# A change to a kernel

A Trainium2 kernel in raw Bass. Each change is traced through the code before it is run; then its result is given, and at the end why.

## The inputs

From the reference program:

~~~python
D_MODEL = 1024
BATCH = 1
SEQ = 256
DEPTH = 2
D_MIX = D_MODEL
N_MIXERS = 4
GROUP_W = D_MIX // N_MIXERS
MLA_HEADS = 4
MLA_V = GROUP_W // MLA_HEADS
MLA_NOPE = MLA_V
MLA_ROPE = MLA_NOPE // 2
MLA_Q_RANK = D_MODEL // 4
MLA_KV_RANK = D_MODEL // 8
ROPE_THETA = 10000.0
MAX_START = 4096
CONV_CH = GROUP_W
CONV_K = 3
GMLP_GROUPS = 4
GMLP_CHUNK = 128
NSA_HEADS = 4
NSA_DH = GROUP_W // NSA_HEADS
CMP_LEN = 32
CMP_STRIDE = 16
CMP_HIDDEN = 4 * NSA_DH
SEL_LEN = 64
N_SELECT = 16
WINDOW = 512
Q_BLOCK = 128
FORCE_SCORE = 1e4
D_FF = 7 * D_MODEL // 2
N_EXPERTS = 8
TOP_K = 2
EPS = 1e-6
NEG = -1e30
IN_SIZES = (MLA_Q_RANK, MLA_KV_RANK, MLA_ROPE,
            CONV_CH, CONV_CH, CONV_CH,
            GROUP_W, GROUP_W,
            NSA_HEADS * NSA_DH,
            NSA_DH, NSA_DH, NSA_DH, NSA_DH, NSA_DH, NSA_DH,
            NSA_HEADS * 3)
D_IN = sum(IN_SIZES)
kernel_name = 'hybrid_mla_conv_gmlp_nsa_moe'
~~~

The reference program's inputs, by name, type and shape:

~~~text
x: float32 [1, 256, 1024]
positions: int32 [1, 256]
attn_norm: float32 [2, 1024]
w_in: float32 [2, 1024, 2348]
mla_q_norm: float32 [2, 256]
mla_w_uq: float32 [2, 256, 384]
mla_kv_norm: float32 [2, 128]
mla_w_ukv: float32 [2, 128, 512]
conv_w: float32 [2, 3, 256]
gmlp_ln: float32 [2, 256]
gmlp_w_s: float32 [2, 4, 128, 128]
gmlp_b_s: float32 [2, 4, 128]
nsa_pe_k: float32 [2, 32, 64]
nsa_w1_k: float32 [2, 2048, 256]
nsa_w2_k: float32 [2, 256, 64]
nsa_pe_v: float32 [2, 32, 64]
nsa_w1_v: float32 [2, 2048, 256]
nsa_w2_v: float32 [2, 256, 64]
group_norm: float32 [2, 4, 256]
w_o: float32 [2, 1024, 1024]
ffn_norm: float32 [2, 1024]
dense_w_gate: float32 [1, 1024, 3584]
dense_w_up: float32 [1, 1024, 3584]
dense_w_down: float32 [1, 3584, 1024]
moe_router: float32 [1, 1024, 8]
moe_w_gate: float32 [1, 8, 1024, 3584]
moe_w_up: float32 [1, 8, 1024, 3584]
moe_w_down: float32 [1, 8, 3584, 1024]
final_norm: float32 [1024]
~~~

## The kernel

This version passes the check below. Parts that the changes do not touch are left out, as marked.

~~~python
from contextlib import ExitStack
import concourse.bass as bass
from concourse import mybir
ALU = mybir.AluOpType
ACT = mybir.ActivationFunctionType
F32 = mybir.dt.float32
F32R = mybir.dt.float32r
I32 = mybir.dt.int32
AX_X = mybir.AxisListType.X
# ... lines 10 to 16 stand in the diff
DH = 64
CMP_STRIDE, CMP_LEN = 16, 32
# ... lines 19 to 22 left out
W = 512
RING = 3
PARTS = 3
def hybrid_trunk(nc, x, positions, rope_inv, attn_norm, w_in, mla_q_norm, mla_w_uq, mla_kv_norm, mla_w_ukv,
# ... lines 27 to 29 left out
    _, SEQ, D = x.shape
    L = attn_norm.shape[0]
    NB = SEQ // P
    KT = D // P
# ... lines 34 to 36 left out
    E = moe_w_gate.shape[1]
# ... lines 38 to 47 left out
    NIN = len(IN_CHUNKS)
    MIX = NIN + 4
    assert MIX % RING == 0
    ORDER = [(0, 0, 0), (0, 0, 1), (1, 0, 0), (1, 0, 1)]
# ... lines 52 to 54 left out
    PIECES = len(ORDER)
# ... lines 56 to 62 left out
    SLOTS, FEW = P, P // 2
# ... lines 64 to 76 left out
    STEP_CHUNK = [MOE_CHUNKS[c] for _, c in STEPS]
    STEP_NARROW = [NARROW[a] for a, _ in STEPS]
    assert [a for a, c in STEPS if c == MC - 1] == list(range(E))
    MOE_ORDER = []
# ... lines 81 to 105 left out
    row_at, rows = {}, 0
    for name, n in (("attn", L * KT), ("ffn", L * KT), ("q", L * QR // P), ("kv", L * KVR // P),
                    ("group", L * KT), ("bs", L * 4), ("pe_k", L * 16), ("pe_v", L * 16)):
        row_at[name] = rows
        rows += n
    assert rows <= P
    with ExitStack() as ctx:
        def sb(name, shape, dt=F32):
            return ctx.enter_context(nc.sbuf_tensor(name, shape, dt))
        def sem(name):
            return ctx.enter_context(nc.semaphore(name))
        bank = [ctx.enter_context(nc.psum_tensor(f"bank{i}", [P, W], F32)) for i in range(8)]
        with nc.sbuf_tensor("ring_l", [P, RING, KT * W], F32R) as ring_l:
            pass
        ring = sb("ring", [P, RING, KT * W])
        with nc.sbuf_tensor("more", [P, KT * W // 2], F32) as more:
            pass
        with nc.sbuf_tensor("more_l", [P, KT * W // 2], F32R) as more_l:
# ... lines 124 to 126 left out
        with nc.sbuf_tensor("most", [P, 2, KT * W // 2], F32) as most:
            pass
        with nc.sbuf_tensor("most_l", [P, 2, KT * W // 2], F32R) as most_l:
# ... lines 130 to 142 left out
        with nc.sbuf_tensor("mask_r", [P, 3, P], F32R) as mask_r:
# ... lines 144 to 165 left out
        part_h = sb("part_h", [P, PARTS, KT * W // 2], F32R)
        with nc.sbuf_tensor("part_in", [P, PARTS, KT * W // 2], F32) as part_in:
# ... lines 168 to 174 left out
        with nc.sbuf_tensor("fetch_3", [P, D], F32) as fetch_3:
# ... lines 176 to 180 left out
        with nc.sbuf_tensor("first", [P, 2, 2 * W], F32R) as first:
            pass
        xs = sb("xs", [P, NB, D])
        with nc.sbuf_tensor("pxh", [P, KT, SEQ], F32R) as pxh:
            pass
        xT = sb("xT", [P, KT, SEQ])
# ... lines 187 to 189 left out
        cols = sb("cols", [P, P])
        ident = sb("ident", [P, P])
        amask = sb("amask", [P, P])
        tri = sb("tri", [P, P])
        ones = sb("ones", [P, P])
# ... lines 195 to 197 left out
        iota_s = sb("iota_s", [P, P])
# ... lines 199 to 209 left out
        w_r = sb("w_r", [P, KT, E])
        bn = sb("bn", [P, NB, 6])
        mv = sb("mv", [P, NB, 2])
        fold = sb("fold", [P, 16])
        with nc.sbuf_tensor("fetch_2", [P, D], F32) as fetch_2:
# ... lines 215 to 227 left out
        gsig = sb("gsig", [P, NB, HEADS * 3])
        coef = sb("coef", [P, 3, NB * HEADS])
# ... lines 230 to 241 stand in the diff
        cnt = sb("cnt", [P, 2])
        total = sb("total", [P, E])
        okey = sb("okey", [P, 2, E])
        rank_key = sb("rank_key", [P, E])
        rank_at = sb("rank_at", [P, E])
        row_at_rank = sb("row_at_rank", [P, E])
        rank_cmp = sb("rank_cmp", [P, E, E])
        rank_hot = sb("rank_hot", [P, E, E])
        row_base = sb("row_base", [P, E])
        rank = sb("rank", [P, E])
        place = sb("place", [P, E])
        cap = sb("cap", [P, E])
        stays = sb("stays", [P, E])
        order_f = sb("order_f", [P, E])
        order_i = sb("order_i", [P, E], I32)
# ... lines 257 to 260 left out
        pick = sb("pick", [P, 3 * NB, E])
        col = sb("col", [P, 3 * NB])
# ... lines 263 to 268 stand in the diff
        kgate = sb("kgate", [P, 2, NB])
        krow_f = sb("krow_f", [P, 2, NB])
        krow = sb("krow", [P, 2, NB], mybir.dt.uint32)
        parked = nc.dram_tensor("parked", [rows_before(E - 1), D], F32).ap()
        fetched = [xT[:, 0:KT // 2, :].rearrange("p k t -> p (k t)"), xT[:, KT // 2:, :].rearrange("p k t -> p (k t)"),
# ... lines 274 to 279 left out
        s_hi = sem("high_part_ready")
# ... lines 281 to 298 left out
        s_chain = sem("vector_chain")
        s_achain = sem("scalar_chain")
        s_pchain = sem("pool_chain")
        s_ms = sem("mean_square_ready")
        s_rs = sem("rms_scale_ready")
        s_xs = sem("rows_scaled")
# ... lines 305 to 307 left out
        s_hb = sem("residual_block_ready")
        s_hms = sem("block_mean_square")
        s_hrs = sem("block_scale")
        s_yg = sem("gmlp_out")
        s_ym = sem("mla_out")
        s_xp = sem("rows_turned_in_psum")
        s_xTa = sem("turned_by_scalar")
        s_xTv = sem("turned_by_vector")
# ... lines 316 to 372 left out
        s_sg = sem("silu_ready")
        s_hid = sem("hidden_ready")
# ... lines 375 to 381 stand in the diff
        s_over = sem("crowded_experts_known")
        s_rk = sem("ranks_in_psum")
        s_gm = sem("slot_matrices_ready")
        s_col = sem("expert_columns")
# ... lines 386 to 394 left out
        m_sg = sem("moe_silu_ready")
        m_hid = sem("moe_hidden_ready")
# ... lines 397 to 402 stand in the diff
        m_xl = sem("moe_rows_low")
        m_ggp = sem("moe_gates_turned")
# ... lines 405 to 412 left out
        m_ord = sem("expert_order_known")
        def columns(name, i):
            c = row_at[name] + i
            return cols[:, c:c + 1]
# ... lines 417 to 486 left out
        def gather_bank(e, r):
            return bank[6 + r if e == 0 else 7 if e == 1 else 1 + 2 * r]
# ... lines 489 to 524 left out
        XB = KT // 2
        FFN_BANK = (3, 4, 5, 6)
        block = ctx.enter_context(nc.Block())
        @block.sync
        def _(sp):
# ... lines 530 to 584 left out
            def load_experts():
                expert = [0] * E
                for j, (part, m, i) in enumerate(MOE_ORDER):
# ... lines 588 to 604 left out
                    if part < 2:
                        k = KT * W // 2 // n
                        src = w[i * k * P:(i + 1) * k * P, c:c + n]
                    else:
                        k = 2
                        src = w[c + i * k * P:c + (i + 1) * k * P, :]
# ... lines 611 to 618 left out
            for dst, src in row_loads[1::2]:
                sp.dma_start(dst, src).then_inc(s_rows, 16)
# ... lines 621 to 630 left out
            for b in range(NB):
                sp.wait_ge(s_y, 2 * L + b + 1)
                sp.dma_start(out[0, b * P:(b + 1) * P, :], xs[:, b, :]).then_inc(s_out, 16)
            sp.wait_ge(s_out, 16 * NB)
        @block.gpsimd
        def _(pool):
            pc_n = [0]
            def link(ins):
                pc_n[0] += 1
                ins.then_inc(s_pchain, 1)
                pool.wait_ge(s_pchain, pc_n[0])
# ... lines 642 to 648 stand in the diff
            pool.wait_ge(s_zero, 1)
            link(pool.iota(iota_i[:, :], [[1, P]], base=0, channel_multiplier=0))
# ... lines 651 to 653 left out
            link(pool.affine_select(out=amask[:, :], in_=amask[:, :], compare_op=ALU.is_ge, fill=NEG,
# ... lines 655 to 672 left out
            pool.tensor_copy(iota_s[:, :], iota_i[:, :]).then_inc(s_const, 1)
# ... lines 674 to 713 left out
        def _(pe):
            def mm(o, lhsT, rhs, start, stop):
                return nc.tensor.matmul(o, lhsT, rhs, start=start, stop=stop)
# ... lines 717 to 982 left out
            def ffn(f, blocks, c=0, g=0):
# ... lines 984 to 989 left out
                def piece(j):
# ... lines 991 to 1008 left out
                    else:
                        if hh == 0:
                            pe.wait_ge(s_hTl, c * FS + (n + 1))
                        for b in range(blocks):
                            for k in range(2):
                                for side in range(2):
                                    ks = slice(k * D + side * W, k * D + (side + 1) * W)
                                    xs_ = slice((2 * hh + k) * P, (2 * hh + k + 1) * P)
                                    last = product3(bank[4 + 2 * b + side][:, :], hTh[:, b, xs_], hTl[:, b, xs_],
# ... lines 1018 to 1020 left out
                for j in range(PIECES - 2):
                    piece(j)
                    part, n, hh = ORDER[j]
# ... lines 1024 to 1028 left out
            def gather(n):
                pe.wait_ge(s_gm, n + 1)
                for k in range(KT):
                    for b in range(NB):
                        last = mm(bank[6 + k // 4][:, (k % 4) * P:(k % 4 + 1) * P], xs[:, b, k * P:(k + 1) * P],
                                  gm[:, b, :], b == 0, b == NB - 1)
                last.then_inc(s_xep, 1)
            def turn_gates(n):
                for b in range(NB):
                    last = turn(bank[3][:, b * P:(b + 1) * P], gg[:, b, :])
                last.then_inc(s_ggp, 1)
            pe.wait_ge(s_ident, 1)
            for l in range(L):
# ... lines 1042 to 1047 left out
                mix(l)
                attend(l)
# ... lines 1050 to 1071 stand in the diff
                    for half in range(2):
                        last = mm(bank[6 - 2 * b + half][:, :], ggT[:, b, :], ye[:, half * W:(half + 1) * W],
# ... lines 1074 to 1083 stand in the diff
                    for k in range(KT):
                        for b in range(NB):
                            last = mm(gather_bank(e, 0)[:, k * FEW:(k + 1) * FEW], xs[:, b, k * P:(k + 1) * P],
                                      gm[:, b, 0:FEW], b == 0, b == NB - 1)
                    last.then_inc(m_xep, 1)
                    return
                for k in range(KT // 2):
                    for b in range(NB):
                        kk_ = KT // 2 * r + k
                        last = mm(gather_bank(e, r)[:, k * P:(k + 1) * P], xs[:, b, kk_ * P:(kk_ + 1) * P],
# ... lines 1094 to 1100 stand in the diff
            def scatter_last(r):
                if r == 0:
# ... lines 1103 to 1105 left out
                mm(bank[4 + r][:, :], ggT[:, b, :], ye[:, half * W:(half + 1) * W], True, True).then_inc(m_ysp, 1)
            def turn_moe(m, half):
# ... lines 1108 to 1113 left out
                for k in range(STEP_CHUNK[m][1] // (2 * P) if STEP_NARROW[m] else 4):
                    last = turn(bank[6][:, k * P:(k + 1) * P], hid[:, half, k * P:(k + 1) * P])
                last.then_inc(m_hT, 1)
            def narrow_piece(j):
                part, m, i = MOE_ORDER[j]
                (e, chunk), n = STEPS[m], STEP_CHUNK[m][1]
                wide = n // 2
                w = MOE_IN[j % MOE_SLOTS]
                if part < 2:
                    ks = KT * W // 2 // n
# ... lines 1124 to 1130 left out
                    for k in range(ks):
                        for t in range(2):
                            kk_, at_ = i * ks + k, k * n + t * wide
                            last = mm(bank[2 * part][t * FEW:(t + 1) * FEW, 0:wide], xn[:, kk_, :],
                                      w[:, at_:at_ + wide], kk_ == 0, kk_ == KT - 1)
                else:
# ... lines 1137 to 1141 left out
                    for k in range(2):
                        for side in range(2):
                            kk_, at_ = 2 * i + k, k * D + side * W
                            t, c = divmod(kk_, wide // P)
                            last = mm(bank[7][side * FEW:(side + 1) * FEW, :],
                                      hTn[:, c * P + t * FEW:c * P + (t + 1) * FEW], w[:, at_:at_ + W],
                                      chunk == 0 and kk_ == 0, chunk == MC - 1 and kk_ == n // P - 1)
                last.then_inc(s_used, 1)
            def moe_piece(j):
                part, m, i = MOE_ORDER[j]
# ... lines 1152 to 1157 left out
                pe.wait_ge(s_lo, PIECES + WIDE_N[j] + 1)
                wh, wl = part_h[:, WIDE_N[j] % PARTS, :], MOE_LOW[j % MOE_SLOTS]
# ... lines 1160 to 1166 stand in the diff
                                if NARROW[g]:
                                    pe.wait_ge(m_xe, rounds_before(g + 1))
                                else:
                                    pe.wait_ge(m_xl, rounds_before(g + 1, low=True))
                        if m == GATES_STEP + 1:
                            pe.wait_ge(m_ggT, 1)
# ... lines 1173 to 1178 stand in the diff
                            last = product3(bank[2 * part + half][:, :], xh[:, kk_, cs], xl[:, kk_, cs],
                                            wh[:, at_:at_ + W], wl[:, at_:at_ + W], kk_ == 0, kk_ == KT - 1)
                else:
                    if i % 2 == 0:
                        pe.wait_ge(m_hTl, turns_before(m, low=True) + i // 2 + 1)
                    if i == 0 and chunk == 0:
                        past(pe, m_ye, outs_before(e))
                    for side in range(2):
                        for k in range(2):
                            kk_, at_ = 2 * i + k, k * D + side * W
                            hs_ = slice((kk_ % 4) * P, (kk_ % 4 + 1) * P)
                            last = product3(bank[4 + side][:, :], hTh[:, kk_ // 4, hs_], hTl[:, kk_ // 4, hs_],
                                            wh[:, at_:at_ + W], wl[:, at_:at_ + W],
                                            chunk == 0 and kk_ == 0, chunk == MC - 1 and kk_ == n // P - 1)
                last.then_inc(s_used, 1)
# ... lines 1194 to 1218 left out
        def _(act):
            act.wait_ge(s_vz, 1)
            for dst, src in row_loads[0::2]:
                act.dma_start(dst, src).then_inc(s_rows, 16)
            def copy(dst, src, scale=1.0):
                return nc.scalar.activation(dst, src, ACT.Copy, scale=scale)
            sq = [0]
            def square(src, scale, total):
                if sq[0]:
                    act.wait_ge(s_achain, sq[0])
                sq[0] += 1
                nc.scalar.activation(junk[:, 0:src.shape[-1]], src, ACT.Square, scale=scale,
                                     accum_out=total).then_inc(s_achain, 1)
            def squares_done(signal):
                act.wait_ge(s_achain, sq[0])
                act.sem_inc(signal, 1)
            def mean_squares():
# ... lines 1236 to 1246 stand in the diff
                copy(part_h[:, j % PARTS, :], piece_in[j % (2 * RING)]).then_inc(s_hi, 1)
            def split_moe(j):
                n = WIDE_N[j]
                moe_landed(act, j)
                act.wait_ge(s_used, PIECES + (WIDE_J[n - PARTS] if n >= PARTS else n - PARTS) + 1)
                copy(part_h[:, n % PARTS, :], MOE_IN[j % MOE_SLOTS]).then_inc(s_hi, 1)
            def in_high(l, p):
# ... lines 1254 to 1263 left out
                elif l and not hh:
                    act.wait_ge(s_used, PIECES)
# ... lines 1266 to 1286 left out
            for l in range(L):
# ... lines 1288 to 1408 left out
                squares_done(s_gms)
                for j in AHEAD[0]:
                    if l:
# ... lines 1412 to 1432 stand in the diff
                            past(act, s_hid, c * FS + n)
                            if blocks == 2:
                                act.wait_ge(s_hrs, NB)
                            for b in range(blocks):
                                i = nc.scalar.activation(sg[:, b, :], bank[b][:, :], ACT.Silu,
                                                         scale=rs[:, b:b + 1] if blocks == 2 else 1.0)
# ... lines 1439 to 1448 left out
            act.wait_ge(s_lm, 1)
            nc.scalar.activation(gd[:, 1, :], gd[:, 0, :], ACT.Exp).then_inc(s_le, 1)
            def rows_from(m):
                act.wait_ge(s_used, m * PIECES + (E + 2) * PIECES)
# ... lines 1453 to 1463 left out
            def rows_high(e, r):
# ... lines 1465 to 1471 left out
                for k in range(KT // 2):
                    kk_ = KT // 2 * r + k
# ... lines 1474 to 1530 left out
            act.wait_ge(s_h, 2 * L)
            mean_squares()
        @block.vector
        def _(dve):
            ch = [0]
            def link(ins):
                ch[0] += 1
                ins.then_inc(s_chain, 1)
                dve.wait_ge(s_chain, ch[0])
            def tt(o, a, b, op):
                return nc.vector.tensor_tensor(o, a, b, op)
            def ts(o, a, s1, s2, op0, op1=None):
                if op1 is None:
                    return nc.vector.tensor_scalar(o, a, s1, None, op0)
                return nc.vector.tensor_scalar(o, a, s1, s2, op0, op1)
            dve.wait_ge(s_const, 1)
            link(nc.vector.tensor_reduce(fold[:, :], ident[:, :].rearrange("p (c r) -> p r c", c=4)[:, 0:16, :],
                                         AX_X, ALU.add))
# ... lines 1549 to 1560 stand in the diff
                   ALU.subtract).then_inc(s_lo, 1)
            def split_moe(j):
                n = WIDE_N[j]
                dve.wait_ge(s_hi, PIECES + n + 1)
                tt(MOE_LOW[j % MOE_SLOTS], MOE_IN[j % MOE_SLOTS], part_h[:, n % PARTS, :].bitcast(F32),
                   ALU.subtract).then_inc(s_lo, 1)
            def in_low(l, p):
# ... lines 1568 to 1570 left out
                tt(half_part(in_l, p, n)[:, k:, :], half_chunk(chunk_mix[l] + j, hh, n)[:, k:, :],
                   half_part(in_h, p, n)[:, k:, :].bitcast(F32), ALU.subtract).then_inc(s_inl, 1)
            def first_low(l):
                dve.wait_ge(s_fh, l + 1)
                tt(first[:, 1, :].rearrange("p (k n) -> p k n", k=2), half_chunk(chunk_mix[l], 0, W)[:, 0:2, :],
                   first[:, 0, :].rearrange("p (k n) -> p k n", k=2).bitcast(F32), ALU.subtract).then_inc(s_fl, 1)
            def scale_group(g):
                for b in range(NB):
                    c = 8 + NB * g + b
                    i = ts(xs[:, b, g * GW:(g + 1) * GW], y[:, b, g * GW:(g + 1) * GW], rs[:, c:c + 1], None,
                           ALU.mult)
                return i
            def group_out(l, g, b):
                dve.wait_ge(s_xp, XB * (3 * l + 1) + g + 1)
# ... lines 1585 to 1595 stand in the diff
                for k in range(KT):
                    if k % 2 == 0:
                        dve.wait_ge(s_pxh, 4 * l + k // 2 + 1)
                    i = nc.vector.scalar_tensor_tensor(
                        out=pxl[:, k, :], in0=bank[k // 2][:, (k % 2) * SEQ:(k % 2 + 1) * SEQ],
                        scalar=columns("attn", KT * l + k), in1=pxh[:, k, :].bitcast(F32), op0=ALU.mult, op1=ALU.subtract)
                    i.then_inc(s_pxl if k % 2 else s_xTv, 1)
# ... lines 1603 to 1607 left out
                for j, (c, n) in enumerate(IN_CHUNKS):
# ... lines 1609 to 1617 left out
                    if j == 1:
                        dve.wait_ge(s_crs, l + 1)
                        for b in range(NB):
                            ts(cn[:, b, 0:QR], proj[:, b, CQ:CQ + QR], rs[:, 2 + b:3 + b], None, ALU.mult)
                            i = ts(cn[:, b, QR:], proj[:, b, CKV:CKV + KVR], rs[:, 4 + b:5 + b], None, ALU.mult)
                        i.then_inc(s_cn, 1)
                    if j == NIN - 3:
                        dve.wait_ge(s_pea, NIN * l + j + 1)
# ... lines 1626 to 1631 stand in the diff
                            i = tt(conv_k[:, k, :, :], conv_u[:, :, :], w, ALU.mult)
                        i.then_inc(s_cu, 1)
                        if l == 0:
# ... lines 1635 to 1646 left out
                            ts(ang[:, :, :], ang[:, :, :], PI_SAFE, -PI_SAFE, ALU.min, ALU.max).then_inc(s_ang, 1)
# ... lines 1648 to 1772 left out
                tt(y[:, :, 3 * GW:], nsa_t[:, 0], nsa_t[:, 1], ALU.add).then_inc(s_y, 1)
# ... lines 1774 to 1781 left out
                for b in range(NB):
                    for j in range(2):
                        dve.wait_ge(s_wo, 4 * l + 2 * b + j + 1)
                        tt(h[:, b, j * W:(j + 1) * W], h[:, b, j * W:(j + 1) * W],
                           bank[WO_BANK[b][j]][:, :], ALU.add).then_inc(s_hb, 1)
                dve.wait_ge(s_hb, 4 * (l + 1))
# ... lines 1788 to 1795 stand in the diff
                            dve.wait_ge(s_xh, k // 2 + 1)
                        i = nc.vector.scalar_tensor_tensor(
                            out=xl[:, k, :], in0=bank[FFN_BANK[k // 2]][:, (k % 2) * SEQ:(k % 2 + 1) * SEQ],
                            scalar=columns("ffn", k), in1=xh[:, k, :].bitcast(F32),
                            op0=ALU.mult, op1=ALU.subtract)
                        i.then_inc(s_xl if k % 2 else s_xTv, 1)
                    def ffn(f, blocks, c=0, g=0):
                        def product(n):
                            dve.wait_ge(s_sg, c * FS + (n + 1))
                            dve.wait_ge(s_used, f * PIECES + (AT[1, n, 1] + 1))
# ... lines 1806 to 1823 left out
                    dve.wait_ge(s_used, PIECES)
                    for half in range(2):
                        for b in range(NB):
                            tt(h[:, b, half * W:(half + 1) * W], h[:, b, half * W:(half + 1) * W],
                               bank[4 + 2 * b + half][:, :], ALU.add).then_inc(s_hd, 1)
                    dve.wait_ge(s_hd, 2 * NB)
                    dve.sem_inc(s_h, 1)
# ... lines 1831 to 1861 stand in the diff
                   eqm[:, None, :].to_broadcast([P, 3 * NB, E]), ALU.mult).then_inc(s_col, 1)
                ts(cnt[:, 0:1], cnt[:, 0:1], 1.0, None, ALU.add).then_inc(s_col, 1)
                dve.wait_ge(s_col, COLS * n + 3)
# ... lines 1865 to 1874 stand in the diff
                dve.wait_ge(s_xe, n + 1)
                for k in range(KT):
                    i = nc.vector.scalar_tensor_tensor(
                        out=xl[:, k, 0:P], in0=bank[6 + k // 4][:, (k % 4) * P:(k % 4 + 1) * P],
                        scalar=columns("ffn", KT * (L - 1) + k), in1=xh[:, k, 0:P].bitcast(F32),
                        op0=ALU.mult, op1=ALU.subtract)
                i.then_inc(s_xl, 1)
            def add(m):
# ... lines 1883 to 1890 left out
            def moe_rows_low(e, r):
                dve.wait_ge(m_xe, rounds_before(e) + r + 1)
                side = WIDE_AT.index(e) % 2
                for k in range(KT // 2):
                    kk_, cs = KT // 2 * r + k, slice(side * P, (side + 1) * P)
# ... lines 1896 to 1900 left out
            def moe_product(m):
# ... lines 1902 to 1904 left out
                if STEP_NARROW[m]:
                    wide = STEP_CHUNK[m][1] // 2
# ... lines 1907 to 1933 left out
            def add_fetched(n):
# ... lines 1935 to 1937 left out
                nc.vector.scalar_tensor_tensor(out=h[:, b, :], in0=fetched[n], scalar=kgate[:, k, b:b + 1],
                                               in1=h[:, b, :], op0=ALU.mult, op1=ALU.add).then_inc(m_comb, 1)
            def add_last(r):
                dve.wait_ge(m_ysp, r + 1)
# ... lines 1942 to 1968 stand in the diff
            link(nc.vector.tensor_tensor_scan(okey[:, 1, :], ones[:, 0:E], okey[:, 0, :], 0.0,
                                              ALU.mult, ALU.add))
            link(nc.vector.tensor_reduce(over_f[:, 0:1], okey[:, 1, :], AX_X, ALU.max))
            link(tt(okey[:, 0, :], okey[:, 0, :], okey[:, 1, :], ALU.mult))
            link(tt(over_e[:, :, :], okey[:, 0:1, :].to_broadcast([P, MAX_OVER, E]),
# ... lines 1974 to 1977 left out
            for j in range(E * PIECES + 1):
# ... lines 1979 to 1986 left out
                if p == ROWS_KNOWN_AT:
                    token_rows()
# ... lines 1989 to 1995 stand in the diff
                add_fetched(n)
            dve.wait_ge(m_comb, 2 * NB)
            for r in range(4):
                add_last(r)
# ... lines 2000 to 2013 stand in the diff
            dve.sem_inc(s_h, 1)
            dve.wait_ge(s_rs, L + 1)
            for b in range(NB):
                nc.vector.scalar_tensor_tensor(out=xs[:, b, :], in0=h[:, b, :], scalar=rs[:, b:b + 1],
# ... lines 2018 to 2039 left out
~~~

## The check

Each version is built for the chip and then run in the instruction-level simulator with its race detector on. The run must end, and the outputs must be finite and agree with the reference within bounds. A version can fail by a data race, a semaphore race, a deadlock, NaN or inf, wrong values, a read of memory that it has not written, or a refusal by the build. The simulator fills memory that was never written with NaN and refuses most reads of bytes that still belong to an earlier tile.

## Change 1, to the kernel above

~~~diff
--- before.py
+++ after.py
@@ -10,7 +10,7 @@
 P = 128
 EPS = 1e-6
 NEG = -1e30
-HUGE = 3.0e38
+TINY = 1.2e-38
 NOPE, ROPE, HEADS = 64, 32, 4
 QK = NOPE + ROPE
 HALF = ROPE // 2
@@ -230,12 +230,11 @@
         ms = sb("ms", [P, 16])
         rs = sb("rs", [P, 16])
         lg = sb("lg", [P, NB, E])
-        lg2 = sb("lg2", [P, NB, E])
         w8 = sb("w8", [P, E])
         rt_a = sb("rt_a", [P, NB, E])
+        above = sb("above", [P, NB, E])
         oh = sb("oh", [P, 2, NB, E])
         top = sb("top", [P, 2, NB])
-        fst = sb("fst", [P, NB])
         gw = sb("gw", [P, 2, NB])
         gd = sb("gd", [P, 3, NB])
         rsg = sb("rsg", [P, 3, NB, E])
@@ -263,6 +262,10 @@
         gm = sb("gm", [P, NB, P])
         gg = sb("gg", [P, NB, P])
         ggT = sb("ggT", [P, NB, P])
+        w_r4 = gm[:, :, :].rearrange("p b t -> p (b t)").rearrange("p (k n) -> p k n", k=KT)
+        margin = gg[:, :, 0:E * E].rearrange("p b (e f) -> p b e f", f=E)
+        beats = ggT[:, :, 0:E * E].rearrange("p b (e f) -> p b e f", f=E)
+        lgT = ggT[:, :, :].rearrange("p b t -> p (b t)")
         keep = sb("keep", [P, NB, E])
         kval = sb("kval", [P, NB, E])
         ksel = sb("ksel", [P, 2, NB, E])
@@ -375,7 +378,9 @@
         s_hT = sem("hidden_turned")
         s_hTh = sem("hidden_turned_high")
         s_hTl = sem("hidden_turned_low")
+        s_wr = sem("router_weights_scaled")
         s_lp = sem("logits_in_psum")
+        s_lt = sem("logit_parts_ready")
         s_lm = sem("logit_gap_ready")
         s_le = sem("logit_gap_exp")
         s_sel = sem("selection_ready")
@@ -397,6 +402,7 @@
         m_hT = sem("moe_hidden_turned")
         m_hTh = sem("moe_hidden_turned_high")
         m_hTl = sem("moe_hidden_turned_low")
+        m_first = sem("first_slot_matrix_ready")
         m_gm = sem("moe_slot_matrices_ready")
         m_xep = sem("moe_rows_in_psum")
         m_xe = sem("moe_rows_high")
@@ -642,7 +648,7 @@
             pool.memset(vrows[:, :], 0.0).then_inc(s_vz, 1)
             for t, v in ((ident, 0.0), (amask, 0.0), (tri, 1.0), (ones, 1.0), (neghalf, -0.5), (hidR, 0.0),
                          (vcd, 0.0), (pc, 0.0), (shift, 0.0), (carry, 0.0), (cmask, 0.0), (cvalid, 1.0),
-                         (cnt, 0.0)):
+                         (cnt, 1.0)):
                 ap = t[tuple(slice(None) for _ in t.shape)]
                 last = pool.memset(ap, v)
             last.then_inc(s_zero, 1)
@@ -1050,22 +1056,33 @@
                 output(l)
                 turn_ffn_rows(l)
                 pe.wait_ge(s_h, 2 * l + 1)
-                if l:
-                    pe.wait_ge(s_xTa, 4 * (3 * l + 2) + 4)
-                    pe.wait_ge(s_xTv, 4 * (3 * l + 2) + 4)
-                else:
+                if l == 0:
                     ffn(0, 2)
+            def warm(count):
+                for _ in range(count):
+                    mm(bank[7][:, :], part_h[:, 0, 0:P], part_h[:, 0, 0:W], True, True)
+            pe.wait_ge(s_wr, 1)
+            pe.wait_ge(s_hi, PIECES + 1)
+            t = 4 * (3 * (L - 1) + 2)
+            for i in range(KT // 2):
+                pe.wait_ge(s_xTv if i % 2 else s_xTa, t + 2 * (i // 2 + 1))
+                for k in (2 * i, 2 * i + 1):
+                    c = 32 * (k % 4)
+                    last = mm(bank[0][c:c + 32, 0:SEQ], w_r4[:, k, :], xT[:, k, :],
+                              k < 4, k >= 4)
+            last.then_inc(s_lp, 1)
+            warm(2)
+            pe.wait_ge(s_lt, 1)
             for b in range(NB):
-                for k in range(KT):
-                    i = mm(bank[0][:, b * E:(b + 1) * E], xT[:, k, b * P:(b + 1) * P], w_r[:, k, :],
-                           k == 0, k == KT - 1)
-            i.then_inc(s_lp, 1)
+                last = mm(bank[1][:, b * E:(b + 1) * E], lgT[:, b * P:(b + 1) * P], fold[:, 0:E], True, True)
+            last.then_inc(s_lp, 1)
+            warm(4)
             pe.wait_ge(s_sel, 1)
-            mm(bank[1][:, 0:E], tri[:, :], rsg[:, 1, 0, :], True, True)
-            mm(bank[1][:, E:2 * E], tri[:, :], rsg[:, 1, 1, :], True, False)
-            mm(bank[1][:, E:2 * E], ones[:, :], rsg[:, 1, 0, :], False, True)
-            mm(bank[1][:, 2 * E:3 * E], ones[:, :], rsg[:, 1, 0, :], True, False)
-            mm(bank[1][:, 2 * E:3 * E], ones[:, :], rsg[:, 1, 1, :], False, True).then_inc(s_rk, 1)
+            mm(bank[2][:, 0:2 * E], tri[:, :], rsg[:, 1].rearrange("p b e -> p (b e)"), True, False)
+            mm(bank[2][:, E:2 * E], ones[:, :], rsg[:, 1, 0, :], False, True).then_inc(s_rk, 1)
+            for b in range(NB):
+                last = mm(bank[0][:, 0:E], ones[:, :], rsg[:, 1, b, :], b == 0, b == NB - 1)
+            last.then_inc(s_rk, 1)
             def scatter(m):
                 pe.wait_ge(s_ye, m + 1)
                 for b in range(NB):
@@ -1074,10 +1091,20 @@
                                   True, True)
                 last.then_inc(s_ysp, 1)
             def gather_expert(e, r):
-                if e == 0 and r == 0:
-                    pe.wait_ge(s_xs, 1)
+                if e == 0:
+                    if r == 0:
+                        pe.wait_ge(s_xs, 1)
+                    for k in range(KT // 2):
+                        for b in range(NB):
+                            if r == 0 and k == 0:
+                                pe.wait_ge(m_first, b + 1)
+                            kk_ = KT // 2 * r + k
+                            last = mm(gather_bank(e, r)[:, k * P:(k + 1) * P], xs[:, b, kk_ * P:(kk_ + 1) * P],
+                                      gm[:, b, :], b == 0, b == NB - 1)
+                    last.then_inc(m_xep, 1)
+                    return
                 if r == 0:
-                    pe.wait_ge(m_gm, e + 1)
+                    pe.wait_ge(m_gm, e)
                 if e == 1:
                     pe.wait_ge(m_xl, rounds_before(1, low=True))
                 if NARROW[e]:
@@ -1094,7 +1121,7 @@
                                   gm[:, b, :], b == 0, b == NB - 1)
                 last.then_inc(m_xep, 1)
             def turn_gates_last():
-                pe.wait_ge(m_gm, E)
+                pe.wait_ge(m_gm, E - 1)
                 for b in range(NB):
                     last = turn(bank[1][:, b * P:(b + 1) * P], gg[:, b, :])
                 last.then_inc(m_ggp, 1)
@@ -1160,7 +1187,7 @@
                 if part < 2:
                     ks = KT * W // 2 // n
                     if i == 0 and part == 0:
-                        if chunk == 0:
+                        if chunk == 0 and m:
                             pe.wait_ge(m_xl, rounds_before(e + 1, low=True))
                         for g, at in GATHER_STEP.items():
                             if g > 1 and at == m - 1:
@@ -1173,6 +1200,8 @@
                         past(pe, m_sg, m)
                     if i == 0 and part == 1:
                         past(pe, m_hid, m)
+                    if (part, m) == (0, 0) and i * ks % (KT // 2) == 0:
+                        pe.wait_ge(m_xl, i * ks // (KT // 2) + 1)
                     for half in range(n // W):
                         for k in range(ks):
                             kk_, at_ = i * ks + k, k * n + half * W
@@ -1236,11 +1265,11 @@
                 for b in range(NB):
                     square(h[:, b, :], D ** -0.5, ms[:, b:b + 1])
                 squares_done(s_ms)
-            def turned(t, name, first):
-                for k in (0, 1, 4, 5):
+            def turned(t):
+                for k in (0, 4):
                     act.wait_ge(s_xp, XB * t + k // 2 + 1)
-                    copy(xT[:, k, :], bank[FFN_BANK[k // 2]][:, (k % 2) * SEQ:(k % 2 + 1) * SEQ],
-                         columns(name, first + k)).then_inc(s_xTa, 1)
+                    copy(xT[:, k:k + 2, :].rearrange("p k t -> p (k t)"),
+                         bank[FFN_BANK[k // 2]][:, :]).then_inc(s_xTa, 2)
             def split(f, j):
                 piece_ready(act, f, j)
                 past(act, s_used, f * PIECES + (j - PARTS + 1))
@@ -1412,21 +1441,27 @@
                         split_moe(j)
                     else:
                         split(l, j)
-                def block_squares():
+                def block_squares(b):
+                    act.wait_ge(s_hb, 4 * l + 2 * b + 2)
+                    square(h[:, b, :], D ** -0.5, ms[:, b:b + 1])
+                    squares_done(s_hms)
+                if l:
+                    block_squares(0)
+                    turned(3 * l + 2)
+                    block_squares(1)
+                    act.wait_ge(s_xp, XB * (3 * l + 2))
                     for b in range(NB):
-                        act.wait_ge(s_hb, 4 * l + 2 * b + 2)
-                        square(h[:, b, :], D ** -0.5, ms[:, b:b + 1])
-                        squares_done(s_hms)
-                if l:
-                    turned(3 * l + 2, "ffn", KT * l)
-                    block_squares()
+                        act.wait_ge(s_hrs, NB * l + b + 1)
+                        i = copy(xs[:, b, :], h[:, b, :], rs[:, b:b + 1])
+                    i.then_inc(s_xs, 1)
                 else:
                     for k in range(KT):
                         if k % 2 == 0:
                             act.wait_ge(s_xp, XB * 2 + k // 2 + 1)
                         copy(xh[:, k, :], bank[FFN_BANK[k // 2]][:, (k % 2) * SEQ:(k % 2 + 1) * SEQ],
                              columns("ffn", k)).then_inc(s_xh if k % 2 else s_xTa, 1)
-                    block_squares()
+                    for b in range(NB):
+                        block_squares(b)
                     def ffn(f, blocks, c=0):
                         def silu(n):
                             act.wait_ge(s_used, f * PIECES + (AT[0, n, 1] + 1))
@@ -1549,12 +1584,6 @@
             link(ts(w8[:, :], iota_s[:, 0:E], -1.0, float(E), ALU.mult, ALU.add))
             link(ts(rank_key[:, :], iota_s[:, 0:E], 0.0, float(1 << 16), ALU.is_equal, ALU.mult))
             link(tt(rank_key[:, :], rank_key[:, :], w8[:, :], ALU.add))
-            def scale_rows(l):
-                dve.wait_ge(s_xp, XB * (3 * l + 2))
-                dve.wait_ge(s_hrs, NB * (l + 1))
-                for b in range(NB):
-                    i = ts(xs[:, b, :], h[:, b, :], rs[:, b:b + 1], None, ALU.mult)
-                i.then_inc(s_xs, 1)
             def split(g, j):
                 dve.wait_ge(s_hi, g * PIECES + (j + 1))
                 tt(part_l[:, j % PARTS, :], piece_in[j % (2 * RING)], part_h[:, j % PARTS, :].bitcast(F32),
@@ -1585,11 +1614,11 @@
                 for k in (2 * g, 2 * g + 1):
                     ts(xT[:, k, :], bank[b][:, (k % 2) * SEQ:(k % 2 + 1) * SEQ], columns("group", KT * l + k), None,
                        ALU.mult).then_inc(s_xTv, 1)
-            def turned(t, name, first):
-                for k in (2, 3, 6, 7):
+            def turned(t):
+                for k in (2, 6):
                     dve.wait_ge(s_xp, XB * t + k // 2 + 1)
-                    ts(xT[:, k, :], bank[FFN_BANK[k // 2]][:, (k % 2) * SEQ:(k % 2 + 1) * SEQ], columns(name, first + k), None,
-                       ALU.mult).then_inc(s_xTv, 1)
+                    nc.vector.tensor_copy(xT[:, k:k + 2, :].rearrange("p k t -> p (k t)"),
+                                          bank[FFN_BANK[k // 2]][:, :]).then_inc(s_xTv, 2)
             for l in range(L):
                 if l == 0:
                     dve.wait_ge(s_cols, 1)
@@ -1626,6 +1655,11 @@
                         dve.wait_ge(s_pev, NIN * l + j + 1)
                         if l == 0:
                             dve.wait_ge(s_small, SMALL)
+                            c_ = row_at["ffn"] + KT * (L - 1)
+                            for r in range(32 // E):
+                                i = tt(w_r4[:, :, r * E:(r + 1) * E], w_r[:, :, :],
+                                       cols[:, c_:c_ + KT, None].to_broadcast([P, KT, E]), ALU.mult)
+                            i.then_inc(s_wr, 1)
                         link(tt(conv_u[:, :, :], proj[:, :, CC:CC + GW], proj[:, :, CHV:CHV + GW], ALU.mult))
                         for k in range(3):
                             w = cw_row[:, l:l + 1, k * GW:(k + 1) * GW].to_broadcast([P, NB, GW])
@@ -1788,8 +1822,7 @@
                 dve.sem_inc(s_h, 1)
                 dve.sem_inc(s_y, 1)
                 if l:
-                    turned(3 * l + 2, "ffn", KT * l)
-                    scale_rows(l)
+                    turned(3 * l + 2)
                 else:
                     for k in range(KT):
                         if k % 2 == 0:
@@ -1831,31 +1864,46 @@
                     dve.wait_ge(s_h, 2)
             dve.wait_ge(s_lp, 1)
             wide = [P, NB, E]
-            link(tt(lg[:, :, :], bank[0][:, 0:NB * E].rearrange("p (b e) -> p b e", b=NB),
-                    rs[:, 0:NB, None].to_broadcast(wide), ALU.mult))
-            for k in range(2):
-                src = lg if k == 0 else lg2
-                link(nc.vector.tensor_reduce(top[:, k, :], src[:, :, :], AX_X, ALU.max))
-                link(tt(rt_a[:, :, :], src[:, :, :], top[:, k, :, None].to_broadcast(wide), ALU.is_equal))
-                link(tt(rt_a[:, :, :], rt_a[:, :, :], w8[:, None, :].to_broadcast(wide), ALU.mult))
-                link(nc.vector.tensor_reduce(fst[:, :], rt_a[:, :, :], AX_X, ALU.max))
-                link(tt(oh[:, k], rt_a[:, :, :], fst[:, :, None].to_broadcast(wide), ALU.is_equal))
-                if k == 0:
-                    link(ts(lg2[:, :, :], oh[:, 0], -HUGE, None, ALU.mult))
-                    link(tt(lg2[:, :, :], lg2[:, :, :], lg[:, :, :], ALU.add))
-            tt(gd[:, 0, :], top[:, 1, :], top[:, 0, :], ALU.subtract).then_inc(s_lm, 1)
-            tt(rsg[:, 1], oh[:, 0], oh[:, 1], ALU.add).then_inc(s_sel, 1)
-            dve.wait_ge(s_le, 1)
-            link(ts(gd[:, 2, :], gd[:, 1, :], 1.0, None, ALU.add))
-            link(nc.vector.reciprocal(gw[:, 0, :], gd[:, 2, :]))
-            link(tt(gw[:, 1, :], gd[:, 1, :], gw[:, 0, :], ALU.mult))
-            for k in range(2):
-                link(tt(oh[:, k], oh[:, k], gw[:, k, :, None].to_broadcast(wide), ALU.mult))
-            link(tt(rsg[:, 2], oh[:, 0], oh[:, 1], ALU.add))
-            dve.wait_ge(s_rk, 1)
-            nc.vector.tensor_copy(total[:, :], bank[1][:, NB * E:(NB + 1) * E])
-            link(nc.vector.tensor_copy(rsg[:, 0].rearrange("p b e -> p (b e)"), bank[1][:, 0:NB * E]))
-            def slots(n, key, done):
+            nc.vector.tensor_copy(lgT, bank[0][:, 0:SEQ]).then_inc(s_lt, 1)
+            link(tt(rank_hot[:, :, :], iota_s[:, None, 0:E].to_broadcast([P, E, E]),
+                    iota_s[:, 0:E, None].to_broadcast([P, E, E]), ALU.is_ge))
+            link(ts(rank_hot[:, :, :], rank_hot[:, :, :], TINY, None, ALU.mult))
+            dve.wait_ge(s_lp, 2)
+            link(nc.vector.tensor_copy(lg[:, :, :].rearrange("p b e -> p (b e)"), bank[1][:, 0:NB * E]))
+            for b in range(NB):
+                i = tt(margin[:, b], lg[:, b, None, :].to_broadcast([P, E, E]),
+                       lg[:, b, :, None].to_broadcast([P, E, E]), ALU.subtract)
+            link(i)
+            for b in range(NB):
+                i = tt(beats[:, b], margin[:, b], rank_hot[:, :, :], ALU.is_ge)
+            link(i)
+            link(nc.vector.tensor_reduce(above[:, :, :], beats, AX_X, ALU.add))
+            ts(rsg[:, 1], above[:, :, :], 2.0, None, ALU.is_lt).then_inc(s_sel, 1)
+            def gates():
+                for k in range(2):
+                    i = ts(oh[:, k], above[:, :, :], float(k), None, ALU.is_equal)
+                link(i)
+                for k in range(2):
+                    link(tt(rt_a[:, :, :], oh[:, k], lg[:, :, :], ALU.mult))
+                    link(nc.vector.tensor_reduce(top[:, k, :], rt_a[:, :, :], AX_X, ALU.add))
+                link(tt(gd[:, 0, :], top[:, 1, :], top[:, 0, :], ALU.subtract))
+                tt(gd[:, 0, :], gd[:, 0, :], rs[:, 0:NB], ALU.mult).then_inc(s_lm, 1)
+            def gates_shared():
+                dve.wait_ge(s_le, 1)
+                link(ts(gd[:, 2, :], gd[:, 1, :], 1.0, None, ALU.add))
+                link(nc.vector.reciprocal(gw[:, 0, :], gd[:, 2, :]))
+                link(tt(gw[:, 1, :], gd[:, 1, :], gw[:, 0, :], ALU.mult))
+                for k in range(2):
+                    link(tt(oh[:, k], oh[:, k], gw[:, k, :, None].to_broadcast(wide), ALU.mult))
+                link(tt(rsg[:, 2], oh[:, 0], oh[:, 1], ALU.add))
+            def first_slots():
+                dve.wait_ge(s_rk, 1)
+                link(nc.vector.tensor_copy(rsg[:, 0].rearrange("p b e -> p (b e)"), bank[2][:, 0:NB * E]))
+                for b in range(NB):
+                    ts(gm[:, b, :], iota_s[:, :], rsg[:, 0, b, 0:1], rsg[:, 1, b, 0:1],
+                       ALU.is_equal, ALU.mult).then_inc(m_first, 1)
+            def slots(n, key, done, shares):
+                n = n - 1
                 ts(eqm[:, :], key, cnt[:, 0:1], None, ALU.is_equal).then_inc(s_col, 1)
                 dve.wait_ge(s_col, COLS * n + 1)
                 tt(pick[:, :, :], rsg[:, :, :, :].rearrange("p k b e -> p (k b) e"),
@@ -1865,10 +1913,11 @@
                 nc.vector.tensor_reduce(col[:, :], pick[:, :, :], AX_X, ALU.add).then_inc(s_col, 1)
                 dve.wait_ge(s_col, COLS * n + 4)
                 for b in range(NB):
-                    ts(gm[:, b, :], iota_s[:, :], col[:, b:b + 1], col[:, NB + b:NB + b + 1],
-                       ALU.is_equal, ALU.mult)
-                    i = ts(gg[:, b, :], iota_s[:, :], col[:, b:b + 1], col[:, 2 * NB + b:2 * NB + b + 1],
+                    i = ts(gm[:, b, :], iota_s[:, :], col[:, b:b + 1], col[:, NB + b:NB + b + 1],
                            ALU.is_equal, ALU.mult)
+                    if shares:
+                        i = ts(gg[:, b, :], iota_s[:, :], col[:, b:b + 1], col[:, 2 * NB + b:2 * NB + b + 1],
+                               ALU.is_equal, ALU.mult)
                 i.then_inc(done, 1)
             COLS = 4
             def rows_low(n):
@@ -1942,27 +1991,32 @@
                 b, half = divmod(r, 2)
                 tt(h[:, b, half * W:(half + 1) * W], h[:, b, half * W:(half + 1) * W],
                    bank[4 + r][:, :], ALU.add).then_inc(m_add, 1)
-            experts = iota_s[:, 0:E]
-            slots(0, experts, m_gm)
+            def expert_order():
+                square = [P, E, E]
+                dve.wait_ge(s_rk, 2)
+                link(nc.vector.tensor_copy(total[:, :], bank[0][:, 0:E]))
+                link(nc.vector.scalar_tensor_tensor(out=rank_key[:, :], in0=total[:, :], scalar=float(E),
+                                                    in1=rank_key[:, :], op0=ALU.mult, op1=ALU.add))
+                link(tt(rank_cmp[:, :, :], rank_key[:, None, :].to_broadcast(square),
+                        rank_key[:, :, None].to_broadcast(square), ALU.is_gt))
+                link(nc.vector.tensor_reduce(rank[:, :], rank_cmp[:, :, :], AX_X, ALU.add))
+                link(tt(rank_hot[:, :, :], rank[:, :, None].to_broadcast(square),
+                        iota_s[:, None, 0:E].to_broadcast(square), ALU.is_equal))
+                link(tt(rank_cmp[:, :, :], rank_hot[:, :, :], rank_at[:, None, :].to_broadcast(square), ALU.mult))
+                link(nc.vector.tensor_reduce(place[:, :], rank_cmp[:, :, :], AX_X, ALU.add))
+                link(tt(rank_cmp[:, :, :], place[:, None, :].to_broadcast(square),
+                        iota_s[:, 0:E, None].to_broadcast(square), ALU.is_equal))
+                link(tt(rank_cmp[:, :, :], rank_cmp[:, :, :], iota_s[:, None, 0:E].to_broadcast(square), ALU.mult))
+                link(nc.vector.tensor_reduce(order_f[:, :], rank_cmp[:, :, :], AX_X, ALU.add))
+                nc.vector.tensor_copy(order_i[:, :], order_f[:, :]).then_inc(m_ord, 1)
+            first_slots()
+            expert_order()
+            gates()
             for j in AHEAD[1]:
                 split_moe(j)
             moe_rows_low(0, 0)
             moe_rows_low(0, 1)
-            square = [P, E, E]
-            link(nc.vector.scalar_tensor_tensor(out=rank_key[:, :], in0=total[:, :], scalar=float(E),
-                                                in1=rank_key[:, :], op0=ALU.mult, op1=ALU.add))
-            link(tt(rank_cmp[:, :, :], rank_key[:, None, :].to_broadcast(square),
-                    rank_key[:, :, None].to_broadcast(square), ALU.is_gt))
-            link(nc.vector.tensor_reduce(rank[:, :], rank_cmp[:, :, :], AX_X, ALU.add))
-            link(tt(rank_hot[:, :, :], rank[:, :, None].to_broadcast(square),
-                    iota_s[:, None, 0:E].to_broadcast(square), ALU.is_equal))
-            link(tt(rank_cmp[:, :, :], rank_hot[:, :, :], rank_at[:, None, :].to_broadcast(square), ALU.mult))
-            link(nc.vector.tensor_reduce(place[:, :], rank_cmp[:, :, :], AX_X, ALU.add))
-            link(tt(rank_cmp[:, :, :], place[:, None, :].to_broadcast(square),
-                    iota_s[:, 0:E, None].to_broadcast(square), ALU.is_equal))
-            link(tt(rank_cmp[:, :, :], rank_cmp[:, :, :], iota_s[:, None, 0:E].to_broadcast(square), ALU.mult))
-            link(nc.vector.tensor_reduce(order_f[:, :], rank_cmp[:, :, :], AX_X, ALU.add))
-            nc.vector.tensor_copy(order_i[:, :], order_f[:, :]).then_inc(m_ord, 1)
+            gates_shared()
             link(ts(cap[:, :], rank[:, :], float(E - NARROWS), float(FEW - SLOTS), ALU.is_ge, ALU.mult))
             link(ts(cap[:, :], cap[:, :], float(SLOTS), None, ALU.add))
             link(tt(okey[:, 0, :], total[:, :], cap[:, :], ALU.is_gt))
@@ -1989,7 +2043,7 @@
                 if p in SLOTS_AT:
                     e = SLOTS_AT[p]
                     dve.wait_ge(m_xep, rounds_before(e))
-                    slots(e, place[:, :], m_gm)
+                    slots(e, place[:, :], m_gm, e == E - 1)
                 if j in WIDE_N and EARLY <= j:
                     split_moe(j)
             for n in range(2 * NB):
@@ -2000,14 +2054,14 @@
             dve.wait_ge(m_add, 4)
             dve.sem_inc(s_ysa, 1)
             dve.wait_ge(m_ggp, 1)
-            dve.wait_ge(s_col, COLS * E)
+            dve.wait_ge(s_col, COLS * (E - 1))
             link(tt(rsg[:, 0], rsg[:, 0], cap[:, None, :].to_broadcast(wide), ALU.subtract))
             link(nc.vector.memset(cnt[:, :], 1.0))
             dve.wait_ge(s_over, 1)
             n_over = dve.value_load(over_i[0:1, 0:1], min_val=0, max_val=MAX_OVER)
             with dve.Fori(0, MAX_OVER) as i:
                 with dve.If(n_over > i):
-                    slots(i + E, okey[:, 0, :], s_gm)
+                    slots(i + E, okey[:, 0, :], s_gm, True)
                     rows_low(i)
                     ffn(i + (E + 1), 1, i + 1, i + (E + 1 - NARROWS))
                     add(i)
~~~

### Trace

1. Diff inventory.
- `HUGE` becomes `TINY`; `lg2` and `fst` go, `above` [P,2,8] comes.
- New views: `w_r4` on `gm`, `margin` on `gg`, `beats` and `lgT` on `ggT`.
- New semaphores `s_wr`, `s_lt`, `m_first`; `cnt` starts at 1.0.
- PE: logits into four partition strips of bank 0, a folding matmul into bank 1, `warm` into bank 7, ranks in bank 2, totals in bank 0.
- PE: `gather_expert(0, r)` waits `m_first`; `m_gm` targets drop by one; the first MoE step waits on `m_xl` in halves.
- ACT: `turned` copies two k at once; ACT takes over the `xs` scaling.
- DVE: `scale_rows` goes; `turned` copies unscaled; `w_r4` is built at l = 0.
- DVE: routing is rewritten as `gates`, `first_slots`, `expert_order`, `gates_shared`; `slots` is renumbered.

2. View shapes. `gm` holds 2*128 = 256 columns, and 256/8 = 32, so `w_r4` is [P,8,32]; r = 0..3 fills columns 0–7, 8–15, 16–23 and 24–31 with copies of `w_r * cols`. All 32 are written before `i.then_inc(s_wr, 1)`. The code waits on `s_small` just above; the loading line of `w_r` is left out. The `cols` read sits behind `dve.wait_ge(s_cols, 1)`.

3. Logit matmuls. c = 32*(k%4): k = 0..3 start strips 0, 32, 64 and 96; k = 4..7 accumulate on them. Does one start clear another strip's bits? The Trainium skill's PSUM page gives the zero region as bank times the 32-partition quadrants written, so the four groups are independent. K is 128 in each, so there is one row tile and distinct column tiles.

4. Folding. `fold[p, r]` is 1 where p%32 == r, from the reduce over `ident` with c=4. Row 32c+e of `lgT` holds expert e over k%4 == c, so `fold[:, 0:E]` adds the four partials. The two writes to bank 1 are single matmuls, each starting and ending its own sum; the second's clear harms nothing.

5. Turn counts. With L = 2, t = 4*5 = 20. i=0: `s_xTa` 22 for k 0,1; i=1: `s_xTv` 22 for k 2,3; i=2: `s_xTa` 24; i=3: `s_xTv` 24. Each copy adds 2, and k = 0, 4 on ACT, 2, 6 on DVE match. The copied width 2*256 = 512 fills one bank exactly.

6. Buffer reuse. `beats` overwrites `lgT` bytes only after `dve.wait_ge(s_lp, 2)`, which the folding matmuls raise. `gm` is overwritten in `first_slots` after `s_rk` 1, past the logits on PE. PE rewrites bank 0 with totals only after `s_lt`, which the DVE copy out of bank 0 raises.

7. `warm` reads `part_h` slot 0 after `s_hi` reaches PIECES+1, the first MoE split. The next writer of slot 0, n = 3, waits on `s_used` for piece 0, which PE issues after `warm`, and matmuls complete in order. Bank 7's attention-side users are left out in part; PE waits `s_h` 3 first, which follows `dve.wait_ge(s_hb, 4 * (l + 1))`.

8. Routing arithmetic. `rank_hot[e,f]` is TINY where f >= e, else 0. `margin[e,f] = lg[f] - lg[e]`, so ties go to the lower index and the diagonal gives 0 >= TINY, false. `above` counts the better experts; under 2 selects two. The positive per-token scale does not alter this order.

9. Ranks. `tri` over both blocks, then `ones` with block 0 on columns 8–15 with start False: the bits are set by the first matmul, so it adds. Totals accumulate over b into bank 0, and DVE reads them after `s_rk` 2.

10. `slots` counts. e=1 gives n=0 with `cnt` 1.0 and waits 1, 3, 4; e=7 gives n=6, ending at 28 = COLS*(E-1). The overflow call i=0 gives n = 7, waiting from 29. `m_gm` reaches 7 = E-1. `m_first` reaches 2 and PE waits 1, then 2. These agree.

11. First MoE step. m = 0 no longer waits for both rounds, but `i * ks % 4 == 0` waits `m_xl` 1 for k 0..3 and 2 for k 4..7. Its bank 0 write follows `m_xl` 1, hence follows DVE's read of totals in `expert_order`.

12. Waits lost with `scale_rows`: `s_xp` XB*(3l+2) and `s_hrs` NB*(l+1). ACT now takes both: `act.wait_ge(s_xp, XB * (3 * l + 2))` and `act.wait_ge(s_hrs, NB * l + b + 1)` before writing `xs`. PE reads `xs` after `s_xs`. So `xs` itself is covered.

13. Does DVE still read `rs`? Yes: `tt(gd[:, 0, :], gd[:, 0, :], rs[:, 0:NB], ALU.mult).then_inc(s_lm, 1)` in `gates`. Earlier, the multiply by `rs[:, 0:NB]` came after DVE's own `s_hrs` wait. Who writes these columns at l = 1? ACT's printed `block_squares` writes only `ms`, and ACT waits for `s_hrs`. DVE's l = 1 path, from the `s_hb` wait through `sem_inc(s_h)`, `turned` and the logits, writes no `rs`. PE cannot write SBUF. That leaves Pool, whose lines are left out, signalling by `s_hrs` after `s_hms`.

14. Is another path from `s_hrs` to that DVE read present? DVE waits before `gates`: `s_xp`, `s_lp` 1 and 2, `s_rk` 1 and 2, and its own chain. PE's side of those: `s_hb` in `turn_ffn_rows`, `s_h` 3, `s_wr`, `s_hi`, `s_xTa` 24, `s_xTv` 24, `s_lt`, `s_sel`. `s_xTa` 24 comes from `turned`, issued after `block_squares(0)` but before `block_squares(1)` and before ACT's `s_hrs` waits. `s_xs`, ACT's first signal behind its l = 1 `s_hrs` waits, is first awaited in `gather_expert`, after both `s_rk` increments.

15. DVE meets `m_xe`, which does descend from `s_xs`, only in `moe_rows_low(0, 0)`, after `gates`. Block 1's square need not even have finished when `s_rk` 2 arrives. So the scale write of l = 1 and the `gates` read of the same bytes have no happens-before edge. The Trainium skill's overview says engines synchronise only through semaphores, so elapsed time supplies no edge. An l = 0 wait on `s_hrs` inside the left-out ffn could only cover the earlier values.

16. Remaining: `gates_shared` waits `s_le`, raised by ACT after `s_lm`; `turn_gates_last` reads `gg` as `slots` writes it at e = 7, where `shares` is true. No wait cycle appears: ACT reaches `s_xs` without needing DVE's routing.

17. Weighing. The arithmetic, counts and views close. The removed DVE wait on `s_hrs` leaves the `rs` read in `gates` unordered with its producer on every schedule; the value may well arrive in time, but the ordering is absent. The forecast is a data race on `rs[:, 0:NB]`.

Verdict before the run: it fails with a data race (chance of passing: 11 in 100).

### Result

The version failed with a data race.

~~~text
RaceCondition: Single-core race (core 0)
READ(rs) without proper synchronization with prior op WRITE(rs) which is Pool instruction #75, but this READ is only synchronized with Pool instructions through #73.
Prior Instruction I-2200 :  PL TensorTensor wait:S[pool_chain]>=25 out=[dt.float32@rs_set:[[16, 128], [1, 1]]] in=[dt.float32@ms_set:[[16, 128], [1, 1]], dt.float32@neghalf_set:[[16, 128], [1, 1]]] op=AluOpType.pow  update:S[block_scale]++1
Current Instruction I-11998 : DVE TensorTensor wait:S[vector_chain]>=82 out=[dt.float32@gd_set:[[6, 128], [1, 2]]] in=[dt.float32@gd_set:[[6, 128], [1, 2]], dt.float32@rs_set:[[16, 128], [1, 2]]] op=AluOpType.mult  update:S[logit_gap_ready]++1
~~~

## Trying a fix

Steps 13 to 15 found this: Pool instruction #75, I-2200, writes `rs` and raises `block_scale` (`s_hrs`); DVE's I-11998 in `gates` is ordered only through Pool #73. The read needs a DVE wait for both l = 1 blocks, `NB * L`.

~~~diff
--- before.py
+++ after.py
@@ -1888,4 +1888,5 @@
                     link(nc.vector.tensor_reduce(top[:, k, :], rt_a[:, :, :], AX_X, ALU.add))
                 link(tt(gd[:, 0, :], top[:, 1, :], top[:, 0, :], ALU.subtract))
+                dve.wait_ge(s_hrs, NB * L)
                 tt(gd[:, 0, :], gd[:, 0, :], rs[:, 0:NB], ALU.mult).then_inc(s_lm, 1)
             def gates_shared():
~~~

`s_hrs` gains NB per layer, so `NB * L` = 4 covers both columns, and ACT waits for the same last count before raising `s_xs`. The producers need only `s_hb` and ACT's squares, which precede ACT's wait on `s_lm`, so no cycle should arise. The final norm rewrites `rs` after `s_h` 2L, behind this read. The remaining risk is a second race in the new bank and buffer reuse, whose earlier users are partly left out. Chance of passing: 83 in 100.

The patched version passed the check.

The run confirms that the race on `rs` is gone and that no further fault shows in the simulator; the patched version was not run on a chip. The patch cures the fault. It gives up letting `gates` finish ahead of the block scales. A wait at the head of `gates` would also do, but would hold more back. The statements before the run that "The producers need only `s_hb` and ACT's squares" and that the final norm rewrites `rs` after `s_h` 2L rest on left-out Pool lines.

## Why change 1 failed

Engines order each other only through semaphores, as the Trainium skill's overview says, so a DVE read of Pool's output needs a wait that descends from that write. Before the change the wait in `scale_rows`, `dve.wait_ge(s_hrs, NB * (l + 1))`, protected the later read too. On a chip the same edge is missing: a late Pool write would leave older contents in the gate gap, giving wrong gates without an error. How often is not run.

The trace in hindsight. The forecast was right, and by the real cause. Steps 12 to 15 decided it, and their argument holds. One detail of step 13 is false: `block_squares` writes not only `ms` but also `junk`, through `square`, which does not touch `rs`. Step 13 inferred Pool as the writer from left-out lines; the message confirms it. Step 7 rested partly on left-out users of bank 7, and step 2 on the unseen load of `w_r`. In the patched version, which differs only by the added wait, the simulator reports no fault at either, nor in the strip accumulation or the slot counts for e = 1 to 7; whether the inputs hold a tie or a crowded expert is not shown. The trace named no second fault, and the run of the patched version showed none.

To carry over. When work moves from one engine to another together with its semaphore wait, list every later read or write on the old engine that the wait ordered, and find for each another wait there that descends from the access it must follow.
